# A change to a kernel

A Trainium2 kernel in raw Bass. Each change is traced through the code before it is run; then its result is given, and at the end why.

## The inputs

From the reference program:

~~~python
D_MODEL = 1024
BATCH = 1
SEQ = 1024
DEPTH = 1
CHUNK = 64
HEAD_DIM = 64
A_Q_HEADS = 8
A_KV_HEADS = 2
A_GROUP = A_Q_HEADS // A_KV_HEADS
WINDOW = 128
WIN_CHUNKS = WINDOW // CHUNK
KEY_SPAN = WIN_CHUNKS * CHUNK
B_HEADS = 4
B_V_DIM = 2 * HEAD_DIM
Q_BLOCK = 128
D_FF = 4 * D_MODEL
PLE_DIM = 256
NUM_BUCKETS = 32
MAX_DISTANCE = 128
N_BIAS_HEADS = A_Q_HEADS + B_HEADS
A_Q_W = A_Q_HEADS * HEAD_DIM
A_KV_W = A_KV_HEADS * HEAD_DIM
B_QK_W = B_HEADS * 2 * HEAD_DIM
B_V_W = B_HEADS * B_V_DIM
IN_W = A_Q_W + 2 * A_KV_W + 2 * B_QK_W + B_V_W
MIX_W = A_Q_W + B_V_W
EPS = 1e-6
kernel_name = "hybrid_swa_sink_diffattn_block"
_drawn_inputs = setup_inputs
def setup_inputs(seed: int = 0) -> dict:
    key = jax.random.key(seed)
    ks = jax.random.split(key, 20)
    f32 = jnp.float32
    nrm = lambda k, shape, s: jax.random.normal(k, shape, f32) * s
    gain = lambda k, shape: 1.0 + 0.05 * jax.random.normal(k, shape, f32)
    return {
        "x": nrm(ks[0], (BATCH, SEQ, D_MODEL), 1.0),
        "p": nrm(ks[1], (DEPTH, BATCH, SEQ, PLE_DIM), 1.0),
        "attn_norm_g": gain(ks[2], (DEPTH, D_MODEL)),
        "w_in": nrm(ks[3], (DEPTH, D_MODEL, IN_W), D_MODEL ** -0.5),
        "rel_bias": nrm(ks[4], (NUM_BUCKETS, N_BIAS_HEADS), 0.5),
        "sinks": nrm(ks[5], (DEPTH, A_Q_HEADS), 1.0),
        "lam_q1": nrm(ks[6], (DEPTH, HEAD_DIM), 0.1),
        "lam_k1": nrm(ks[7], (DEPTH, HEAD_DIM), 0.1),
        "lam_q2": nrm(ks[8], (DEPTH, HEAD_DIM), 0.1),
        "lam_k2": nrm(ks[9], (DEPTH, HEAD_DIM), 0.1),
        "subln_g": gain(ks[10], (DEPTH, B_V_DIM)),
        "w_out": nrm(ks[11], (DEPTH, MIX_W, D_MODEL), MIX_W ** -0.5),
        "mlp_norm_g": gain(ks[12], (DEPTH, D_MODEL)),
        "w_up": nrm(ks[13], (DEPTH, D_MODEL, D_FF), D_MODEL ** -0.5),
        "w_down": nrm(ks[14], (DEPTH, D_FF, D_MODEL), D_FF ** -0.5),
        "ple_norm_g": gain(ks[15], (DEPTH, D_MODEL)),
        "w_ple_gate": nrm(ks[16], (DEPTH, D_MODEL, D_MODEL), D_MODEL ** -0.5),
        "w_ple_proj": nrm(ks[17], (DEPTH, PLE_DIM, D_MODEL), PLE_DIM ** -0.5),
        "final_norm_g": gain(ks[18], (D_MODEL,)),
    }
def setup_inputs(seed=0):
    import zlib
    import numpy as np
    out = dict(_drawn_inputs(seed))
    spreads = {}
    factors = {'sinks': 8.0, 'lam_q1': 104.816, 'lam_k2': 101.248, 'ple_norm_g': 23.09, 'lam_k1': 2.943}
    for name, (base, spread) in spreads.items():
        noise = np.random.default_rng([zlib.crc32(name.encode()), seed]).standard_normal(out[name].shape)
        drawn = base * np.exp(spread * noise) if base else spread * noise
        out[name] = __import__('jax').numpy.asarray(drawn.astype(out[name].dtype))
    for name, factor in factors.items():
        out[name] = (out[name] * factor).astype(out[name].dtype)
    return out
~~~

## The kernel

This version passes the check below. Parts that the changes do not touch are left out, as marked.

~~~python
from contextlib import ExitStack
import numpy as np
import concourse.bass as bass
from concourse import mybir
ALU = mybir.AluOpType
ACT = mybir.ActivationFunctionType
F32 = mybir.dt.float32
F32R = mybir.dt.float32r
AX_X = mybir.AxisListType.X
P = 128
T = 1024
D = 1024
DT = D // P
TT = T // P
HALF = T // 2
HD = 64
A_HEADS, B_HEADS = 8, 4
CHUNKS = 8
# ... lines 19 to 25 left out
N_SLOT = 2 * TT
# ... lines 27 to 34 left out
DONE0 = MLP0 - 2
ORDER = (0, 7, 1, 6, 2, 5, 3, 4)
B11, T1, T2, B22, T3, T4, B21 = range(7)
UP = (B11, T1, T2, B21, T3, B22, T4)
STREAMED = (B11, T1, B21, B22, T4)
# ... lines 40 to 75 left out
def pairs_of(c):
    y, x = (1, 0), (3, 2)
    for n in range(c + 1):
        a, third, b, d = (3, 0, 1, 2) if n == 0 else (y[0], y[1], x[0], x[1])
        x, y = (a, d), (third, b)
    return a, b, third, d
# ... lines 82 to 95 left out
def build(nc, x, p, attn_norm_g, w_in, rel_bias, sinks, lam_q1, lam_k1, lam_q2, lam_k2, subln_g, w_out,
          mlp_norm_g, w_up, w_down, ple_norm_g, w_gate, w_ple, final_norm_g, onehot, out):
    ctx = ExitStack()
    with ctx:
# ... lines 100 to 104 left out
        def at(name, shape, dtype, offset):
            return nc.alloc_sbuf_tensor_at(name, shape, dtype, offset=offset)
        def sem(name):
            return ctx.enter_context(nc.semaphore(name))
        KB_ = 1024
        a_u = area(64 * KB_)
        a_h = area(36 * KB_)
        a_z = area(68 * KB_)
        a_ring = area(24 * KB_)
        a_rstd = area(4 * KB_)
        a_acc = area(4 * KB_)
        a_sq = area(4 * KB_)
# ... lines 117 to 123 stand in the diff
        h = at("h", [P, DT * T], F32, a_h)
        k_b = [at(f"k_b{s}", [P, T], F32, a_h + 8 * s * KB_) for s in range(2)]
# ... lines 126 to 142 left out
        at_a = [at("at_a0", [P, T], F32, a_z + 52 * KB_), at("at_a1", [P, T], F32, a_z + 40 * KB_)]
        bias_a = at("bias_a", [P, A_HEADS * 256], F32, a_z + 60 * KB_)
        z_hi = at("z_hi", [P, DT * T], F32R, a_z)
# ... lines 146 to 153 stand in the diff
        p_raw = at("p_raw", [P, TT * PLE], F32, a_z + 52 * KB_)
        pw_raw = at("pw_raw", [P, 4 * P], F32, a_z + 60 * KB_)
        temp = [at("temp0", [P, T], F32, a_z + 64 * KB_), at("temp1", [P, T], F32, a_h + 32 * KB_)]
        y_out = at("y_out", [P, TT * D], F32, a_z)
        w_raw = at("w_raw", [P, 2 * D], F32, a_ring)
        raw_x = [at("raw_x0", [P, D], F32, a_acc), at("raw_x1", [P, D], F32, a_sq)]
# ... lines 160 to 170 left out
        def small(name, n, parts=P):
            return at(name, [parts, n], F32, area((4 * n + 31) // 32 * 32))
# ... lines 173 to 183 left out
        ssq, mean = small("ssq", 8), small("mean", 8)
        ssq_b = small("ssq_b", 16)
        rs8 = small("rs8", 8)
# ... lines 187 to 197 stand in the diff
            return bank((4, 6, 0, 2, 4, 6, 4, 6)[t], 2)
        def keys_b(k):
# ... lines 200 to 218 left out
        blk_done = sem("blk_done")
# ... lines 220 to 235 left out
        mean_ok, pow_ok = sem("mean_ok"), sem("pow_ok")
# ... lines 237 to 250 left out
        a_s, a_r, a_k, a_n, a_m = sem("a_s"), sem("a_r"), sem("a_k"), sem("a_n"), sem("a_m")
        a_e, a_d, a_rd, a_nr = sem("a_e"), sem("a_d"), sem("a_rd"), sem("a_nr")
        a_t, a_at, a_o = sem("a_t"), sem("a_at"), sem("a_o")
        a_hi, a_lo = sem("a_hi"), sem("a_lo")
        h_back, h_back2 = sem("h_back"), sem("h_back2")
# ... lines 256 to 262 stand in the diff
        raw_x_full = [sem("raw_x_full0"), sem("raw_x_full1")]
        up_copied, up_third, up_sum = sem("up_copied"), sem("up_third"), sem("up_sum")
        b11_hi, b21_hi, b12_ok, b22_hi = sem("b11_hi"), sem("b21_hi"), sem("b12_ok"), sem("b22_hi")
        sums_raw, sums_hi, sums_ready = sem("sums_raw"), sem("sums_hi"), sem("sums_ready")
        b11_lo, t_lo, b21_lo, b22_lo = sem("b11_lo"), sem("t_lo"), sem("b21_lo"), sem("b22_lo")
        lo_saved = [sem(f"lo_saved{n}") for n in range(len(STREAMED))]
# ... lines 269 to 286 left out
        def wait_taken(engine, name, half):
            engine.wait_ge(job_free[JOB_BANK[name, half]], JOB_TURN[name, half] + 1)
# ... lines 289 to 305 left out
        def up_product(c, n):
            return stage_block(2 * c, n)
# ... lines 308 to 311 left out
        def a22_slot(g):
            return (g // 2 + g) % 2
# ... lines 314 to 317 left out
        def up_hi_at(x):
            return (B11, B21, B22, T4, T1, T2, T3).index(x) * 2 * T
        def up_lo_at(c, x):
            if x in STREAMED:
                return stream(c, STREAMED.index(x)) % 2 * 2 * T
            return {T2: 2, T3: 3}[x] * 2 * T
        def down_bank(c, n, i):
            a, b, third, d = pairs_of(c)
            pair = ((a, d), (third, b))[n % 2][i // 2]
# ... lines 327 to 332 stand in the diff
        win_v, wout_v, wgate_v = kview(w_in), kview(w_out), kview(w_gate)
        wup_v, wdown_v, wple_v = kview(w_up), kview(w_down), kview(w_ple)
        wout_a = w_out.rearrange("(k p) n -> p k n", p=HD)
        @block.sync
        def _(sp):
            def raw(s):
# ... lines 339 to 377 left out
            for c in range(4):
                h0 = 4 * (c % 2) + 2 * (c // 2)
# ... lines 380 to 422 left out
            def load_part(dst, full, g, kk, cols):
                c = g // 2
                if g % 2 == 0:
                    src = wup_v[:, 4 * kk:4 * kk + 4, c * HALF + cols * 256:c * HALF + (cols + 1) * 256]
                    sp.dma_start(dst.rearrange("p (k m) -> p k m", m=256), src).then_inc(full, 32)
                else:
                    src = wdown_v[:, 4 * c + 2 * kk:4 * c + 2 * kk + 2, cols * HALF:(cols + 1) * HALF]
                    sp.dma_start(dst.rearrange("p (k m) -> p k m", m=HALF), src).then_inc(full, 32)
            def load_a11(g):
                load_part(w_raw[:, 0:D], raw_full[0], g, 0, 0)
            def load_a21(g):
                load_part(w_raw[:, D:2 * D], raw_full[1], g, 0, 1)
# ... lines 435 to 441 stand in the diff
                m = stream(c, i)
                sp.dma_start(up_lo[:, m % 2 * 2 * T:(m % 2 + 1) * 2 * T].bitcast(F32), lo_save[i]).then_inc(lo_in[m % 2], 16)
            for j in range(DT):
# ... lines 445 to 450 stand in the diff
                    sp.wait_ge(b11_lo, 4)
                    save_lo(0, up_lo[:, 0:2 * T])
            sp.wait_ge(lo_done, OUT1 + 7)
# ... lines 454 to 464 stand in the diff
                g = 2 * c
                if c:
                    sp.wait_ge(blk_done, up_product(c, 0) + 1 - DONE0)
                    load_lo(c, 2)
                sp.wait_ge(s_pool, 2 * g + 2)
                sp.wait_ge(s_dve, 2 * g + 2)
# ... lines 471 to 473 left out
                if c:
                    sp.wait_ge(blk_done, up_product(c, 1) + 1 - DONE0)
                    load_lo(c, 3)
                else:
# ... lines 478 to 483 stand in the diff
                sp.wait_ge(blk_done, up_product(c, 3) + 1 - DONE0)
                if c == 0:
                    sp.wait_ge(lo_saved[2], 16)
                    sp.wait_ge(lo_saved[4], 16)
                load_lo(c, 4)
                sp.wait_ge(lo_done, up_product(c, 6) + 1)
                load_a12(g + 1)
                sp.wait_ge(blk_done, up_product(c, 5) + 1 - DONE0)
                if c == 0:
                    for n in (0, 1, 3):
                        sp.wait_ge(lo_saved[n], 16)
# ... lines 495 to 535 left out
            for t in range(TT - 1):
# ... lines 537 to 540 left out
                sp.dma_start(out[0, t * P:(t + 1) * P, :], y_out[:, t * D:(t + 1) * D]).then_inc(y_out_sp, 16)
            sp.wait_ge(y_out_sp, 16 * (TT - 1))
        @block.gpsimd
        def _(pool):
            def split_lo(b, s):
                pool.wait_ge(hi_done, b + 1)
                nc.gpsimd.tensor_tensor(w_lo[:, s * D:(s + 1) * D], w_raw[:, s * D:(s + 1) * D],
                                        w_hi[:, s * D:(s + 1) * D].bitcast(F32), ALU.subtract).then_inc(lo_done, 1)
            nc.gpsimd.memset(ident[:, :], 0.0).then_inc(gpool, 1)
            pool.wait_ge(gpool, 1)
            nc.gpsimd.affine_select(out=ident[:, :], in_=ident[:, :], compare_op=ALU.not_equal, fill=1.0, base=0,
# ... lines 552 to 558 stand in the diff
                                        u_tokens(u_hi, t).bitcast(F32), ALU.subtract).then_inc(x_lo, 1)
            def root(n):
                pool.wait_ge(mean_ok, n)
                nc.gpsimd.tensor_tensor(rs8[:, :], mean[:, :], mhalf[:, :], ALU.pow).then_inc(pow_ok, 1)
# ... lines 563 to 620 left out
            slot = [w_raw[:, 0:D], w_raw[:, D:2 * D]]
            def raw_lo(b, raw):
                s = b % 2
                pool.wait_ge(hi_done, b + 1)
                nc.gpsimd.tensor_tensor(w_lo[:, s * D:(s + 1) * D], raw, w_hi[:, s * D:(s + 1) * D].bitcast(F32),
                                        ALU.subtract).then_inc(lo_done, 1)
            def sum_s2(g):
                pool.wait_ge(s_dve, 2 * g + 1)
                pool.wait_ge(lo_done, stage_block(g, 0) + 1)
                nc.gpsimd.tensor_tensor(slot[0], s_sum[:, :], slot[0], ALU.subtract).then_inc(s_pool, 1)
            def sum_s4(g):
# ... lines 632 to 638 stand in the diff
                    split_lo(OUT1 + j + 2, j % 2)
                elif j == DT - 2:
                    raw_lo(MLP0, slot[0])
# ... lines 642 to 645 left out
            def square(b, j, n, clears):
                pool.wait_ge(ps_free, DT + j + 1)
                pool.wait_ge(sq_ok, DT + n + clears)
                hj = h[:, bass.ds(j * T, T)]
                nc.gpsimd.tensor_tensor(sqt[:, :], hj, hj, ALU.mult).then_inc(sq_t, 1)
                pool.wait_ge(sq_t, DT + n + 1)
                nc.gpsimd.tensor_tensor(acc[:, :], acc[:, :], sqt[:, :], ALU.add).then_inc(sq_ok, 1)
# ... lines 653 to 662 stand in the diff
                    raw_lo(up_product(c, 1), s_sum[:, :])
                raw_lo(up_product(c, 2), slot[0])
                if c:
                    sum_s4(g)
                    raw_lo(up_product(c, 3), a12[:, :])
# ... lines 668 to 674 stand in the diff
                raw_lo(up_product(c, 6), a22[:, :])
                if c == CHUNKS - 1:
                    break
                g += 1
                a22, a12 = raw_x[a22_slot(g)], raw_x[1 - a22_slot(g)]
# ... lines 680 to 722 left out
        def _(act):
# ... lines 724 to 727 left out
            slot = [w_raw[:, 0:D], w_raw[:, D:2 * D]]
# ... lines 729 to 878 left out
            for v in range(N_SLOT):
                step_a(v)
            def gained_piece(x, i, j, half):
# ... lines 882 to 895 stand in the diff
            def first_hi(b, raw):
                s = b % 2
                act.wait_ge(job_done, block_end(b - 2))
                nc.scalar.copy(w_hi[:, s * D:(s + 1) * D], raw).then_inc(hi_done, 1)
            square_half(DT - 1)
            act.wait_ge(a_o, N_SLOT)
            act.wait_ge(sp_lo, 2 * B_HEADS)
            for i in range(4):
                gained_piece(B11, i, i, 0).then_inc(b11_hi, 1)
            early_hi(OUT1 + 2)
            for i in range(4):
                gained_piece(B21, i, i + 4, 0).then_inc(b21_hi, 1)
            for n, j in enumerate(OUT_ORDER):
                if n and n < DT - 2:
                    early_hi(OUT1 + n + 2)
                elif n == DT - 2:
                    act.wait_ge(raw_full[0], raw_count(0))
                    first_hi(MLP0, slot[0])
# ... lines 914 to 940 stand in the diff
                if c:
                    act.wait_ge(dn_free, 32 * (c - 1) + 30)
                    nc.scalar.copy(bank(2 * b, 2), bank(2 * a, 2)).then_inc(up_copied, 1)
                else:
                    nc.scalar.copy(bank(2 * a, 2), bank(2 * b, 2)).then_inc(up_copied, 1)
            def copy_third(c):
                _, _, third, _ = pairs_of(c)
                act.wait_ge(blk_done, up_product(c, 1) + 1 - DONE0)
                nc.scalar.copy(block_raw[RAW[T4]][:, :], bank(2 * third, 2)).then_inc(up_third, 1)
            for c in range(CHUNKS):
                g = 2 * c
                a22, a12 = a22_slot(g), 1 - a22_slot(g)
                last = c == CHUNKS - 1
                if c:
# ... lines 955 to 991 stand in the diff
                                     scale=g_col[:, 16 + e:17 + e]).then_inc(act_hi, 1)
            def square_tile(e):
                act.wait_ge(sq_ok, 2 * DT + 2 + e)
                nc.scalar.activation(sqt[:, :], h[:, e * T:(e + 1) * T], ACT.Square).then_inc(sq_t, 1)
# ... lines 996 to 1054 left out
        def _(pe):
# ... lines 1056 to 1325 left out
            def sums(n, bank_, squares, missing=0):
                pe.wait_ge(sq_ok, (DT + 1) * n + DT - missing)
# ... lines 1328 to 1332 left out
            def step(o, w0, s, xh, xl, first, last, onto=False):
                wh, wl = w_hi[:, s * D + w0:s * D + w0 + P], w_lo[:, s * D + w0:s * D + w0 + P]
                for m, (w, xx) in enumerate(((wh, xh), (wh, xl), (wl, xh))):
                    mm = nc.tensor.matmul(o, w, xx, start=(first and m == 0), stop=(last and m == 2),
                                          skip_group_check=onto)
# ... lines 1338 to 1343 stand in the diff
                    return
                i = STREAMED.index(x)
                m = stream(c, i)
# ... lines 1347 to 1353 stand in the diff
                o = (b if c == 0 else a, third, b, a, b, d, b)[n]
                s = up_product(c, n) % 2
                pe.wait_ge(lo_done, up_product(c, n) + 1)
# ... lines 1357 to 1370 left out
                if 1 in tiles:
                    mm.then_inc(blk_done, 1)
            def products(c, n):
                b = product(c, n)
                x = (B11, T1, T2, B22, T3, T4, B21)[n]
                xh, xl = block_hi[n % 3], block_lo[RAW[x] if n else B11_LO]
                pe.wait_ge(lo_done, b + 1)
# ... lines 1378 to 1384 stand in the diff
                        pe.wait_ge(dn_free, 32 * c + 16 + 2 * i + 2)
                    for kk in range(2):
                        mm = step(down_bank(c, n, i), kk * HALF + i * P, b % 2, xh[:, half_of(kk)], xl[:, half_of(kk)],
                                  n in (0, 1, 5, 6) and kk == 0, kk == 1, n in (2, 3, 4))
                    mm.then_inc(p_done if i < 3 else blk_done, 1)
            def last_tile(e, row, halves, kks=range(2)):
                b = product(CHUNKS - 1, e // 2)
                hi = ((block_hi[0], block_hi[2]), (block_lo[RAW[T1]], block_hi[1]))[row]
                lo = ((block_lo[B11_LO], block_lo[B12_RAW]), (block_lo[RAW[B21]], block_lo[RAW[B22]]))[row]
                for half in halves:
                    for kk in kks:
                        k = 2 * row + kk
                        mm = step(bank(2 * (e % 4) + half), k * 2 * P + e % 2 * P, b % 2, hi[half][:, half_of(kk)],
                                  lo[half][:, half_of(kk)], k == 0, k == 3)
                return mm
# ... lines 1400 to 1405 stand in the diff
                        spread(2, 4)
                        up_products(c, n, range(1, 2))
                    else:
                        up_products(c, n)
                if c < CHUNKS - 1:
                    for n in range(7):
                        products(c, n)
# ... lines 1413 to 1419 stand in the diff
            for e in range(2):
                last_tile(e, 1, range(1)).then_inc(blk_done if e else p_done, 1)
            for e in range(2, DT):
# ... lines 1423 to 1429 stand in the diff
                last_tile(e, 1, range(2)).then_inc(blk_done if e % 2 else p_done, 1)
# ... lines 1431 to 1501 left out
        def _(dve):
# ... lines 1503 to 1623 left out
            def lo_a(v):
                j0 = 2 * (v % 2)
                hi, lo = u_tokens(u_hi, v // 2, j0, j0 + 2), u_tokens(u_lo, v // 2, j0, j0 + 2)
# ... lines 1627 to 1741 left out
            def gained_lo(j, g0, n):
                dve.wait_ge(act_hi, n + 1)
                nc.vector.scalar_tensor_tensor(out=z_lo[:, bass.ds(j * T, T)], in0=h[:, bass.ds(j * T, T)],
                                               scalar=g_col[:, bass.ds(g0 + j, 1)],
                                               in1=z_hi[:, bass.ds(j * T, T)].bitcast(F32), op0=ALU.mult,
                                               op1=ALU.subtract).then_inc(act_ok, 1)
# ... lines 1748 to 1752 left out
            def gained_rest(x, i, j, half, out_at, hi_ok, n, out_ok):
                o = up_hi_at(x) + i * HALF
                dve.wait_ge(hi_ok, n)
                nc.vector.scalar_tensor_tensor(out=up_lo[:, out_at:out_at + HALF],
# ... lines 1757 to 1789 stand in the diff
                dve.wait_ge(raw_full[1], raw_count(g))
                dve.wait_ge(raw_x_full[x], 32 * (g + 1))
                if g:
                    dve.wait_ge(lo_done, stage_block(g - 1, 5 if g % 2 else 3) + 1)
                nc.vector.tensor_tensor(s_sum[:, :], w_raw[:, D:2 * D], raw_x[x][:, :], ALU.add).then_inc(s_dve, 1)
            def sum_s3(g):
                dve.wait_ge(s_pool, 2 * g + 1)
                dve.wait_ge(s_dve, 2 * g + 1)
                nc.vector.tensor_tensor(w_raw[:, D:2 * D], raw_x[a22_slot(g)][:, :], w_raw[:, 0:D],
                                        ALU.subtract).then_inc(s_dve, 1)
            take_out(DT - 1, 0)
            for i in range(4):
# ... lines 1802 to 1814 stand in the diff
                                               scalar=g_col[:, bass.ds(g0 + j, 1)],
                                               in1=z_hi[:, bass.ds(j * T, T)].bitcast(F32), op0=ALU.mult,
                                               op1=ALU.subtract).then_inc(act_ok, 1)
            def first_blocks():
                dve.wait_ge(blk_done, up_product(0, 0) + 1 - DONE0)
                dve.wait_ge(lo_saved[0], 16)
                for i in range(4):
                    gained_rest(B21, i, i + 4, 0, i * HALF, b21_hi, i + 1, b21_lo)
                dve.wait_ge(blk_done, up_product(0, 1) + 1 - DONE0)
                dve.wait_ge(lo_saved[1], 16)
                for i in range(4):
                    gained_rest(B22, i, i + 4, 1, 2 * T + i * HALF, b22_hi, i + 1, b22_lo)
            def plus_third(c, to, n):
                a, b, third, d = pairs_of(c)
                dve.wait_ge(blk_done, up_product(c, n) + 1 - DONE0)
                dve.wait_ge(up_third, c + 1)
                if c:
                    dve.wait_ge(dn_free, 32 * c)
# ... lines 1833 to 1857 stand in the diff
                    if i < 3:
                        dve.wait_ge(p_done, 21 * c + 3 * n + i + 1)
                    else:
                        dve.wait_ge(blk_done, product(c, n) + 1 - DONE0)
# ... lines 1862 to 1866 left out
                    low, high = h[:, i * T:(i + 1) * T], h[:, (i + 4) * T:(i + 5) * T]
                    if n in (0, 6):
                        to = [low[:, half_of(0)]]
                    elif n in (2, 3):
                        to = [low[:, half_of(1)]]
                    elif n == 1:
                        to = [high[:, half_of(1)]]
                    elif n == 5:
                        to = [high[:, half_of(0)]]
                    else:
# ... lines 1877 to 1883 stand in the diff
                last = c == CHUNKS - 1
# ... lines 1885 to 1889 left out
                dve.wait_ge(blk_done, up_product(c, 3) + 1 - DONE0)
# ... lines 1891 to 1895 left out
                plus_third(c, third, 4)
                dve.wait_ge(up_sum, 2 * c + 2)
# ... lines 1898 to 1932 stand in the diff
                gather(c, 4)
                sum_s1(g + 2)
# ... lines 1935 to 2017 left out
~~~

## The check

Each version is built for the chip and then run in the instruction-level simulator with its race detector on. The run must end, and the outputs must be finite and agree with the reference within bounds. A version can fail by a data race, a semaphore race, a deadlock, NaN or inf, wrong values, a read of memory that it has not written, or a refusal by the build. The simulator fills memory that was never written with NaN and refuses most reads of bytes that still belong to an earlier tile.

## Change 1, to the kernel above

~~~diff
--- before.py
+++ after.py
@@ -117,7 +117,6 @@
         u_hi = [at(f"u_hi{r}", [P, DT * HALF], F32R, a_u + 32 * r * KB_) for r in range(2)]
         u_lo = [at(f"u_lo{r}", [P, DT * HALF], F32R, a_u + (32 * r + 16) * KB_) for r in range(2)]
         up_lo = at("up_lo", [P, 4 * 2 * T], F32R, a_u)
-        t_raw = [[at(f"t_raw{x}_{i}", [P, HALF], F32, a_u + (8 * x + 2 * i) * KB_) for i in range(4)] for x in (1, 2, 3)]
         z_lo = at("z_lo", [P, DT * T], F32R, a_u)
         block_lo = [at(f"block_lo{n}", [P, T], F32R, a_u + (32 + 4 * n) * KB_) for n in range(8)]
         block_raw = [at(f"block_raw{n}", [P, T], F32, a_u + (32 + 4 * n) * KB_) for n in range(8)]
@@ -146,8 +145,7 @@
         up_hi = at("up_hi", [P, 7 * 2 * T], F32R, a_z)
         block_hi = [at(f"block_hi{n}", [P, T], F32R, a_z + (56 + 4 * n) * KB_) for n in range(3)]
         t4_lo = at("t4_lo", [P, 2 * T], F32R, a_z + 56 * KB_)
-        t4_raw = [at(f"t4_raw{i}", [P, HALF], F32, a_z + (56 + 2 * i) * KB_) for i in range(4)]
-        b12_raw = [at(f"b12_raw{n}", [P, HALF], F32, a_z + (64 + 2 * n) * KB_) for n in range(2)]
+        first_a12 = at("first_a12", [P, D], F32, a_z + 64 * KB_)
         s_sum = at("s_sum", [P, D], F32, a_h + 32 * KB_)
         ple_hi = at("ple_hi", [P, 2 * T + 4 * P], F32R, a_z + 32 * KB_)
         ple_lo = at("ple_lo", [P, 2 * T + 4 * P], F32R, a_z + 42 * KB_)
@@ -187,11 +185,12 @@
         mean_b = small("mean_b", 8)
         rs_b = small("rs_b", 8)
         mhalf, gb = small("mhalf", 8), small("gb", 1)
-        mone = small("mone", 8)
         assert base[0] <= nc.sbuf_usable_end, base[0] - nc.sbuf_usable_end
         ps = ctx.enter_context(nc.psum_tensor("ps", [P, 8 * 512], F32))
         def bank(b, n=1):
             return ps[:, 512 * b:512 * (b + n)]
+        def b12_bank(i):
+            return bank((2, 3, 2, 5)[i])
         def y_banks(t):
             return bank((0, 4, 2)[t % 3], 2)
         def x_banks(t):
@@ -256,7 +255,6 @@
         act_hi, act_ok = sem("act_hi"), sem("act_ok")
         sq_t, sq_ok = sem("sq_t"), sem("sq_ok")
         z_pos, z_sq = sem("z_pos"), sem("z_sq")
-        mone_ok = sem("mone_ok")
         t_ok, s_dve, s_pool = sem("t_ok"), sem("s_dve"), sem("s_pool")
         op_hi, op_lo = sem("op_hi"), sem("op_lo")
         p_done, dn_free = sem("p_done"), sem("dn_free")
@@ -327,6 +325,9 @@
             return bank(2 * pair + i % 2)
         RAW = {B11: 0, T3: 1, B22: 2, B21: 3, T1: 4, T2: 5, T4: 6}
         B12_RAW, B11_LO = 1, 7
+        T_BANK = {T1: 0, T2: 1, T3: 4, T4: 5}
+        T_ORDER = (T1, T3, T2, T4)
+        r11, r12, r22, r21 = (block_raw[n] for n in (RAW[B11], B12_RAW, RAW[B22], RAW[B21]))
         LAST = 7 * (CHUNKS - 1)
         def kview(w):
             return w.rearrange("(k p) n -> p k n", p=P)
@@ -435,7 +436,8 @@
             def load_a22(g):
                 load_part(raw_x[a22_slot(g)][:, :], raw_x_full[a22_slot(g)], g, 1, 1)
             def load_a12(g):
-                load_part(raw_x[1 - a22_slot(g)][:, :], raw_x_full[1 - a22_slot(g)], g, 1, 0)
+                to = raw_x[1 - a22_slot(g)] if g else first_a12
+                load_part(to[:, :], raw_x_full[1 - a22_slot(g)], g, 1, 0)
             def save_lo(i, src):
                 sp.dma_start(lo_save[i], src.bitcast(F32)).then_inc(lo_saved[i], 16)
             def load_lo(c, i):
@@ -445,6 +447,8 @@
                 load_out(j, 0)
             sp.wait_ge(b_m, 2 * N_UNIT)
             load_a22(0)
+            sp.wait_ge(a_m, N_SLOT)
+            load_a12(0)
             for i, j in enumerate(OUT_ORDER):
                 load_out(j, 1, OUT1 + i)
                 if i == 4:
@@ -454,11 +458,10 @@
             load_a11(0)
             sp.wait_ge(lo_done, OUT1 + 8)
             load_a21(0)
+            sp.wait_ge(t_lo, 13)
+            save_lo(1, up_lo[:, 2 * T:4 * T])
             sp.wait_ge(t_lo, 16)
-            save_lo(1, up_lo[:, 2 * T:4 * T])
             save_lo(4, t4_lo[:, :])
-            sp.wait_ge(sq_ok, 2 * DT + 1)
-            load_a12(0)
             sp.wait_ge(b21_lo, 4)
             save_lo(2, up_lo[:, 0:2 * T])
             for c in range(CHUNKS):
@@ -478,6 +481,8 @@
                     sp.wait_ge(b22_lo, 4)
                     save_lo(3, up_lo[:, 2 * T:4 * T])
                 sp.wait_ge(lo_done, up_product(c, 3) + 1)
+                if c == 0:
+                    sp.wait_ge(sq_ok, 2 * DT + 1)
                 load_a22(g + 1)
                 sp.wait_ge(lo_done, up_product(c, 4) + 1)
                 load_a21(g + 1)
@@ -552,7 +557,6 @@
                                     pattern=[[-1, P]], channel_multiplier=1).then_inc(const_ok, 1)
             nc.gpsimd.memset(ones[:, :], 1.0).then_inc(const_ok, 1)
             nc.gpsimd.memset(mhalf[:, :], -0.5).then_inc(const_ok, 1)
-            nc.gpsimd.memset(mone[:, :], -1.0).then_inc(mone_ok, 1)
             for t in range(0, TT, 2):
                 pool.wait_ge(x_hi, t + 1)
                 nc.gpsimd.tensor_tensor(u_tokens(u_lo, t), temp[0][:, :].rearrange("p (j t) -> p j t", t=P),
@@ -632,7 +636,8 @@
                 x = 1 - a22_slot(g)
                 pool.wait_ge(raw_x_full[x], 32 * (g + 1))
                 pool.wait_ge(lo_done, stage_block(g, 2) + 1)
-                nc.gpsimd.tensor_tensor(s_sum[:, :], raw_x[x][:, :], slot[0], ALU.subtract).then_inc(s_pool, 1)
+                a12 = raw_x[x] if g else first_a12
+                nc.gpsimd.tensor_tensor(s_sum[:, :], a12[:, :], slot[0], ALU.subtract).then_inc(s_pool, 1)
             add_square(DT - 1)
             for j in range(DT):
                 if j < DT - 2:
@@ -653,10 +658,9 @@
             def clear_acc(stats):
                 pool.wait_ge(stat, stats)
                 nc.gpsimd.memset(acc[:, :], 0.0).then_inc(sq_ok, 1)
-            pool.wait_ge(mone_ok, 1)
             for c in range(CHUNKS):
                 g = 2 * c
-                a22, a12 = raw_x[a22_slot(g)], raw_x[1 - a22_slot(g)]
+                a22, a12 = raw_x[a22_slot(g)], raw_x[1 - a22_slot(g)] if c else first_a12
                 if c:
                     raw_lo(up_product(c, 0), slot[0])
                     sum_s2(g)
@@ -668,7 +672,7 @@
                 else:
                     raw_lo(up_product(c, 3), a12[:, :])
                     pool.wait_ge(mean_ok, 2)
-                    nc.gpsimd.tensor_tensor(rs8[:, :], mean[:, :], mone[:, :], ALU.pow).then_inc(pow_ok, 1)
+                    nc.gpsimd.tensor_tensor(rs8[:, :], mean[:, :], mhalf[:, :], ALU.pow).then_inc(pow_ok, 1)
                     sum_s4(g)
                 raw_lo(up_product(c, 4), slot[1])
                 raw_lo(up_product(c, 5), s_sum[:, :])
@@ -882,14 +886,11 @@
                 o = up_hi_at(x) + i * HALF
                 return nc.scalar.activation(up_hi[:, o:o + HALF], h[:, j * T + half * HALF:j * T + (half + 1) * HALF],
                                             ACT.Copy, scale=g_col[:, 8 + j:9 + j])
-            def t_pieces(i):
-                act.wait_ge(sums_raw, 4 * i + 3)
-                for x, raw in zip((T1, T2, T3), t_raw):
-                    o = up_hi_at(x) + i * HALF
-                    nc.scalar.copy(up_hi[:, o:o + HALF], raw[i][:, :]).then_inc(sums_hi, 1)
-                o = up_hi_at(T4) + i * HALF
-                act.wait_ge(sums_raw, 4 * i + 4)
-                nc.scalar.copy(up_hi[:, o:o + HALF], t4_raw[i][:, :]).then_inc(sums_hi, 1)
+            def t_piece(i, n):
+                x = T_ORDER[n]
+                o = up_hi_at(x) + i * HALF
+                act.wait_ge(sums_raw, 4 * i + n + 1)
+                nc.scalar.copy(up_hi[:, o:o + HALF], bank(T_BANK[x])).then_inc(sums_hi, 1)
             def slot_hi(b, s, n):
                 act.wait_ge(raw_full[s], raw_count(n))
                 raw_hi(b, slot[s])
@@ -914,27 +915,41 @@
                 elif n == DT - 1:
                     act.wait_ge(s_dve, 1)
                     first_hi(MLP0 + 1, s_sum[:, :])
+                if n % 2 == 0 and n:
+                    for m in range(1, 4):
+                        t_piece(n // 2 - 1, m)
                 wait_taken(act, f"O{j}", 1)
                 if n % 2 == 0:
                     if j >= 2:
-                        act.wait_ge(sums_raw, 4 * (j - 2) + 3)
-                    nc.scalar.activation(b12_raw[j % 2][:, :], h[:, j * T + HALF:(j + 1) * T], ACT.Copy,
+                        act.wait_ge(sums_raw, 4 * (j - 2) + 4)
+                        act.wait_ge(t_lo, 4 * (j - 1))
+                    nc.scalar.activation(b12_bank(j), h[:, j * T + HALF:(j + 1) * T], ACT.Copy,
                                          scale=g_col[:, 8 + j:9 + j]).then_inc(b12_ok, 1)
                 else:
                     gained_piece(B22, j - 4, j, 1).then_inc(b22_hi, 1)
                 square_half(DT + n)
-                if n % 2:
-                    t_pieces(j - 4)
+                if n % 2 == 0:
+                    t_piece(j, 0)
+            for m in range(1, 4):
+                t_piece(3, m)
             def sum_hi(b, raw, ready, n):
                 act.wait_ge(ready, n)
                 raw_hi(b, raw)
             def round_block(dst, raw, ready, n):
                 act.wait_ge(ready, n)
-                nc.scalar.copy(dst[:, :], raw[:, :]).then_inc(op_hi, 1)
+                nc.scalar.copy(dst[:, :], raw).then_inc(op_hi, 1)
+            def square_hidden(c, m, raw, to):
+                act.wait_ge(z_pos, 4 * c + m + 1)
+                nc.scalar.activation(to, raw[:, :], ACT.Square).then_inc(z_sq, 1)
             def round_down(c, n, ready, count):
                 if n >= 3:
                     act.wait_ge(blk_done, product(c, n - 3) + 1 - DONE0)
-                round_block(block_hi[n % 3], block_raw[RAW[(B11, T1, T2, B22, T3, T4, B21)[n]]], ready, count)
+                _, _, third, d = pairs_of(c)
+                if n in (1, 2):
+                    raw = bank(2 * (d if n == 1 else third), 2)
+                else:
+                    raw = block_raw[RAW[(B11, T1, T2, B22, T3, T4, B21)[n]]][:, :]
+                round_block(block_hi[n % 3], raw, ready, count)
             def copy_first(c):
                 a, b, _, _ = pairs_of(c)
                 act.wait_ge(blk_done, up_product(c, 0) + 1 - DONE0)
@@ -955,37 +970,44 @@
                     sum_hi(up_product(c, 1), s_sum[:, :], s_dve, 2 * g + 1)
                 copy_first(c)
                 sum_hi(up_product(c, 2), slot[0], s_pool, 2 * g + 1)
-                sum_hi(up_product(c, 3), raw_x[a12][:, :], raw_x_full[a12], 32 * (g + 1))
+                sum_hi(up_product(c, 3), (raw_x[a12] if c else first_a12)[:, :], raw_x_full[a12], 32 * (g + 1))
                 copy_third(c)
+                sum_hi(up_product(c, 4), slot[1], s_dve, 2 * g + 2)
                 if c == 0:
                     take_rstd(2, 4)
-                sum_hi(up_product(c, 4), slot[1], s_dve, 2 * g + 2)
                 sum_hi(up_product(c, 5), s_sum[:, :], s_pool, 2 * g + 2)
+                square_hidden(c, 0, r11, r11[:, :])
                 round_down(c, 0, z_sq, 4 * c + 1)
                 sum_hi(up_product(c, 6), raw_x[a22][:, :], raw_x_full[a22], 32 * (g + 1))
+                square_hidden(c, 1, r22, r22[:, :])
                 if last:
                     break
                 g += 1
                 a22, a12 = a22_slot(g), 1 - a22_slot(g)
                 slot_hi(product(c, 0), 0, g)
-                round_down(c, 1, t_ok, 4 * c + 1)
+                _, _, _, d = pairs_of(c)
+                square_hidden(c, 2, r12, bank(2 * d, 2))
+                round_down(c, 1, t_ok, 4 * c + 2)
                 sum_hi(product(c, 1), s_sum[:, :], s_dve, 2 * g + 1)
-                round_down(c, 2, t_ok, 4 * c + 2)
+                round_down(c, 2, t_ok, 4 * c + 3)
+                square_hidden(c, 3, r21, r21[:, :])
                 sum_hi(product(c, 2), slot[0], s_pool, 2 * g + 1)
                 round_down(c, 3, z_sq, 4 * c + 2)
                 sum_hi(product(c, 3), s_sum[:, :], s_pool, 2 * g + 2)
-                round_down(c, 4, t_ok, 4 * c + 4)
+                round_down(c, 4, t_ok, 4 * c + 1)
                 sum_hi(product(c, 4), slot[1], s_dve, 2 * g + 2)
-                round_down(c, 5, t_ok, 4 * c + 3)
+                round_down(c, 5, t_ok, 4 * c + 4)
                 sum_hi(product(c, 5), raw_x[a22][:, :], raw_x_full[a22], 32 * (g + 1))
                 round_down(c, 6, z_sq, 4 * c + 4)
                 sum_hi(product(c, 6), raw_x[a12][:, :], raw_x_full[a12], 32 * (g + 1))
                 slot_hi(up_product(c + 1, 0), 0, g + 1)
-            round_block(block_hi[1], block_raw[RAW[B22]], z_sq, 4 * CHUNKS - 2)
+            round_block(block_hi[1], r22[:, :], z_sq, 4 * CHUNKS - 2)
             slot_hi(product(CHUNKS - 1, 0), 0, LAST_STAGE)
-            round_block(block_hi[2], block_raw[B12_RAW], z_sq, 4 * CHUNKS - 1)
+            square_hidden(CHUNKS - 1, 2, r12, r12[:, :])
+            round_block(block_hi[2], r12[:, :], z_sq, 4 * CHUNKS - 1)
             slot_hi(product(CHUNKS - 1, 1), 1, LAST_STAGE)
-            round_block(block_lo[RAW[T1]], block_raw[RAW[B21]], z_sq, 4 * CHUNKS)
+            square_hidden(CHUNKS - 1, 3, r21, r21[:, :])
+            round_block(block_lo[RAW[T1]], r21[:, :], z_sq, 4 * CHUNKS)
             def gained_hi(e):
                 act.wait_ge(ps_free, e + 1)
                 nc.scalar.activation(z_hi[:, e * T:(e + 1) * T], h[:, e * T:(e + 1) * T], ACT.Copy,
@@ -1338,6 +1360,8 @@
                 return mm
             def lo_ready(c, n):
                 x = UP[n]
+                if c == 0 and n == 0:
+                    pe.wait_ge(sums_raw, 10)
                 if x not in STREAMED:
                     if c == 0:
                         pe.wait_ge(t_lo, 16)
@@ -1347,7 +1371,7 @@
                 if m >= 4:
                     pe.wait_ge(lo_in[m % 2], stream_count(m))
                 else:
-                    pe.wait_ge((b11_lo, t_lo, b21_lo, b22_lo)[i], (4, 16, 4, 4)[i])
+                    pe.wait_ge((b11_lo, t_lo, b21_lo, b22_lo)[i], (4, 15, 4, 4)[i])
             def up_products(c, n, tiles=range(2)):
                 a, b, third, d = pairs_of(c)
                 x = UP[n]
@@ -1378,7 +1402,12 @@
                 pe.wait_ge(op_lo, 7 * c + n + 1)
                 for i in range(4):
                     if n < 2 and i in (0, 2):
-                        pe.wait_ge(z_sq, 4 * c + (1, 3, 2, 4)[2 * n + i // 2])
+                        if (n, i) == (0, 2):
+                            pe.wait_ge(op_lo, 7 * c + 2)
+                        elif (n, i) == (1, 0):
+                            pe.wait_ge(t_ok, 4 * c + 4)
+                        else:
+                            pe.wait_ge(z_pos, 4 * c + (1, 4)[n])
                     elif n in (2, 3, 4, 5):
                         pe.wait_ge(dn_free, 32 * c + 4 * (n - 2) + i + 1)
                     elif n == 6:
@@ -1400,6 +1429,7 @@
             for c in range(CHUNKS):
                 for n in range(7):
                     if (c, n) == (0, 2):
+                        pe.wait_ge(t_lo, 16)
                         sums(1, 5, acc_mlp)
                     if (c, n) == (0, 3):
                         up_products(c, n, range(1))
@@ -1413,7 +1443,7 @@
             pe.wait_ge(lo_done, product(CHUNKS - 1, 0) + 1)
             pe.wait_ge(op_lo, LAST + 3)
             for e in range(2):
-                pe.wait_ge(z_sq, 4 * (CHUNKS - 1) + 1 + e)
+                pe.wait_ge(z_pos, 4 * (CHUNKS - 1) + 1 + e)
                 last_tile(e, 0, range(2))
                 last_tile(e, 1, range(1, 2))
             pe.wait_ge(op_lo, LAST + 4)
@@ -1423,7 +1453,7 @@
                 if e % 2 == 0:
                     pe.wait_ge(lo_done, product(CHUNKS - 1, e // 2) + 1)
                 if e < 4:
-                    pe.wait_ge(z_sq, 4 * (CHUNKS - 1) + 1 + e)
+                    pe.wait_ge(z_pos, 4 * (CHUNKS - 1) + 1 + e)
                 else:
                     pe.wait_ge(ps_free, e - 3)
                 last_tile(e, 0, range(2))
@@ -1757,33 +1787,34 @@
                                                in0=h[:, j * T + half * HALF:j * T + (half + 1) * HALF],
                                                scalar=g_col[:, 8 + j:9 + j], in1=up_hi[:, o:o + HALF].bitcast(F32),
                                                op0=ALU.mult, op1=ALU.subtract).then_inc(out_ok, 1)
-            def token_sums(i):
-                t1, t2, t3 = (raw[i][:, :] for raw in t_raw)
+            def token_sum(i, n):
+                x = T_ORDER[n]
+                out = bank(T_BANK[x])
                 g0, g4 = g_col[:, 8 + i:9 + i], g_col[:, 12 + i:13 + i]
                 h0 = h[:, i * T:i * T + HALF]
                 h40, h41 = h[:, (i + 4) * T:(i + 4) * T + HALF], h[:, (i + 4) * T + HALF:(i + 5) * T]
-                dve.wait_ge(b12_ok, i + 1)
-                b12 = b12_raw[i % 2][:, :]
-                nc.vector.scalar_tensor_tensor(out=t1, in0=h0, scalar=g0, in1=b12, op0=ALU.mult,
-                                               op1=ALU.subtract).then_inc(sums_raw, 1)
-                nc.vector.scalar_tensor_tensor(out=t3, in0=h41, scalar=g4, in1=b12, op0=ALU.mult,
-                                               op1=ALU.subtract).then_inc(sums_raw, 1)
-                dve.wait_ge(sums_raw, 4 * i + 1)
-                nc.vector.scalar_tensor_tensor(out=t2, in0=h41, scalar=g4, in1=t1, op0=ALU.mult,
-                                               op1=ALU.add).then_inc(sums_raw, 1)
-                dve.wait_ge(sums_raw, 4 * i + 3)
-                nc.vector.scalar_tensor_tensor(out=t4_raw[i][:, :], in0=h40, scalar=g4, in1=t2,
-                                               op0=ALU.mult, op1=ALU.subtract).then_inc(sums_raw, 1)
-            def sums_rest(i):
-                dve.wait_ge(sums_raw, 4 * i + 4)
-                for n, (x, raw) in enumerate(zip((T1, T2, T3), t_raw)):
-                    o, to = up_hi_at(x) + i * HALF, (n + 1) * 2 * T + i * HALF
-                    dve.wait_ge(sums_hi, 4 * i + n + 1)
-                    nc.vector.tensor_tensor(up_lo[:, to:to + HALF], raw[i][:, :], up_hi[:, o:o + HALF].bitcast(F32),
-                                            ALU.subtract).then_inc(t_lo, 1)
-                o = up_hi_at(T4) + i * HALF
-                dve.wait_ge(sums_hi, 4 * i + 4)
-                nc.vector.tensor_tensor(t4_lo[:, i * HALF:(i + 1) * HALF], t4_raw[i][:, :],
+                if x == T1:
+                    in0, g, in1, op = h0, g0, b12_bank(i), ALU.subtract
+                    dve.wait_ge(b12_ok, i + 1)
+                    if i:
+                        dve.wait_ge(sums_raw, 4 * i)
+                        dve.wait_ge(t_lo, 4 * i)
+                elif x == T3:
+                    in0, g, in1, op = h41, g4, b12_bank(i), ALU.subtract
+                elif x == T2:
+                    in0, g, in1, op = h41, g4, bank(T_BANK[T1]), ALU.add
+                else:
+                    in0, g, in1, op = h40, g4, bank(T_BANK[T2]), ALU.subtract
+                    dve.wait_ge(sums_raw, 4 * i + 3)
+                nc.vector.scalar_tensor_tensor(out=out, in0=in0, scalar=g, in1=in1, op0=ALU.mult,
+                                               op1=op).then_inc(sums_raw, 1)
+            def sum_rest(i, n):
+                x = T_ORDER[n]
+                o = up_hi_at(x) + i * HALF
+                to = (up_lo_at(0, x) if x != T4 else 0) + i * HALF
+                dve.wait_ge(sums_raw, 4 * i + n + 1)
+                dve.wait_ge(sums_hi, 4 * i + n + 1)
+                nc.vector.tensor_tensor((t4_lo if x == T4 else up_lo)[:, to:to + HALF], bank(T_BANK[x]),
                                         up_hi[:, o:o + HALF].bitcast(F32), ALU.subtract).then_inc(t_lo, 1)
             def sum_s1(g):
                 x = a22_slot(g)
@@ -1802,13 +1833,18 @@
                 gained_rest(B11, i, i, 0, i * HALF, b11_hi, i + 1, b11_lo)
             dve.wait_ge(h_back2, 32)
             for n, j in enumerate(OUT_ORDER):
-                if n == DT - 1:
-                    sum_s1(0)
                 take_out(j, 1)
-                if n % 2:
-                    wait_taken(dve, f"O{j}", 1)
-                    token_sums(j - 4)
-                    sums_rest(j - 4)
+                wait_taken(dve, f"O{j}", 1)
+                if n % 2 == 0:
+                    token_sum(j, 0)
+                    sum_rest(j, 0)
+                    if n == DT - 2:
+                        sum_s1(0)
+                else:
+                    for m in range(1, 4):
+                        token_sum(j - 4, m)
+                    for m in range(1, 4):
+                        sum_rest(j - 4, m)
             def gained_lo(j, g0, n):
                 dve.wait_ge(act_hi, n + 1)
                 nc.vector.scalar_tensor_tensor(out=z_lo[:, bass.ds(j * T, T)], in0=h[:, bass.ds(j * T, T)],
@@ -1833,25 +1869,21 @@
                 nc.vector.tensor_tensor(bank(2 * to, 2), bank(2 * b, 2), block_raw[RAW[T4]][:, :], ALU.subtract
                                         ).then_inc(up_sum, 1)
             def hidden(c, m, pair, half, raw):
-                n = 4 * c + m
                 z = bank(2 * pair, 2).rearrange("p (i t) -> p i t", t=HALF)
                 to = raw[:, :].rearrange("p (i t) -> p i t", t=HALF)
                 r = rstd[:, half_of(half)].unsqueeze(1).to_broadcast([P, 2, HALF])
                 nc.vector.scalar_tensor_tensor(out=to, in0=z, scalar=0.0, in1=r, op0=ALU.max,
                                                op1=ALU.mult).then_inc(z_pos, 1)
-                dve.wait_ge(z_pos, n + 1)
-                nc.vector.scalar_tensor_tensor(out=to, in0=z, scalar=0.0, in1=to, op0=ALU.max,
-                                               op1=ALU.mult).then_inc(z_sq, 1)
             def rest(count, lo, raw, hi):
                 dve.wait_ge(op_hi, count)
-                nc.vector.tensor_tensor(block_lo[lo][:, :], block_raw[raw][:, :], hi[:, :].bitcast(F32),
-                                        ALU.subtract).then_inc(op_lo, 1)
+                nc.vector.tensor_tensor(block_lo[lo][:, :], raw, hi[:, :].bitcast(F32), ALU.subtract).then_inc(op_lo, 1)
             def rest_of(c, n):
+                _, _, third, d = pairs_of(c)
                 x = RAW[(B11, T1, T2, B22, T3, T4, B21)[n]]
-                rest(7 * c + n + 1, B11_LO if n == 0 else x, x, block_hi[n % 3])
-            def block_sum(to, low, high, op=ALU.subtract):
-                nc.vector.tensor_tensor(block_raw[to][:, :], block_raw[low][:, :], block_raw[high][:, :],
-                                        op).then_inc(t_ok, 1)
+                raw = bank(2 * (d if n == 1 else third), 2) if n in (1, 2) else block_raw[x][:, :]
+                rest(7 * c + n + 1, B11_LO if n == 0 else x, raw, block_hi[n % 3])
+            def block_sum(to, low, high):
+                nc.vector.tensor_tensor(to, low, high, ALU.subtract).then_inc(t_ok, 1)
             def gather(c, n):
                 d0 = 32 * c + 4 * n if n < 5 else 32 * c + 4 * n + 4
                 for i in range(4):
@@ -1877,7 +1909,6 @@
                         to = [high[:, half_of(0)], high[:, half_of(1)]]
                     for hq in to:
                         nc.vector.tensor_tensor(hq, o, hq, ALU.add).then_inc(dn_free, 1)
-            r11, r12, r22, r21 = (block_raw[n] for n in (RAW[B11], B12_RAW, RAW[B22], RAW[B21]))
             for c in range(CHUNKS):
                 a, b, third, d = pairs_of(c)
                 g = 2 * c
@@ -1898,35 +1929,37 @@
                 hidden(c, 1, third, 1, r22)
                 if last:
                     dve.wait_ge(z_sq, 4 * c + 2)
-                    rest(LAST + 2, RAW[B22], RAW[B22], block_hi[1])
+                    rest(LAST + 2, RAW[B22], r22[:, :], block_hi[1])
                 dve.wait_ge(blk_done, up_product(c, 5) + 1 - DONE0)
                 hidden(c, 2, d, 1, r12)
                 dve.wait_ge(z_sq, 4 * c + 3)
                 if last:
-                    rest(LAST + 3, B12_RAW, B12_RAW, block_hi[2])
-                else:
-                    block_sum(RAW[T1], B12_RAW, RAW[B11])
-                    dve.wait_ge(t_ok, 4 * c + 1)
-                    block_sum(RAW[T2], RAW[B22], RAW[T1])
+                    rest(LAST + 3, B12_RAW, r12[:, :], block_hi[2])
+                    dve.wait_ge(blk_done, up_product(c, 6) + 1 - DONE0)
+                    hidden(c, 3, b, 0, r21)
+                    dve.wait_ge(z_sq, 4 * c + 4)
+                    rest(LAST + 4, RAW[B21], r21[:, :], block_lo[RAW[T1]])
+                    break
+                d2, third2 = bank(2 * d, 2), bank(2 * third, 2)
+                block_sum(block_raw[RAW[T3]][:, :], r22[:, :], d2)
+                dve.wait_ge(t_ok, 4 * c + 1)
+                block_sum(d2, d2, r11[:, :])
+                dve.wait_ge(t_ok, 4 * c + 2)
+                block_sum(third2, r22[:, :], d2)
+                rest_of(c, 1)
                 dve.wait_ge(blk_done, up_product(c, 6) + 1 - DONE0)
                 hidden(c, 3, b, 0, r21)
-                dve.wait_ge(z_sq, 4 * c + 4)
-                if last:
-                    rest(LAST + 4, RAW[B21], RAW[B21], block_lo[RAW[T1]])
-                    break
-                dve.wait_ge(t_ok, 4 * c + 2)
-                rest_of(c, 1)
-                block_sum(RAW[T4], RAW[B21], RAW[T2])
                 dve.wait_ge(t_ok, 4 * c + 3)
                 rest_of(c, 2)
+                dve.wait_ge(z_sq, 4 * c + 4)
+                block_sum(block_raw[RAW[T4]][:, :], r21[:, :], third2)
                 gather(c, 0)
-                block_sum(RAW[T3], RAW[B22], B12_RAW)
-                dve.wait_ge(t_ok, 4 * c + 4)
                 rest_of(c, 3)
                 sum_s3(g + 1)
                 gather(c, 1)
                 rest_of(c, 4)
                 gather(c, 2)
+                dve.wait_ge(t_ok, 4 * c + 4)
                 rest_of(c, 5)
                 gather(c, 3)
                 rest_of(c, 6)
~~~

### Trace

1. Hunks in order.
- `t_raw`, `t4_raw` and `b12_raw` go. `first_a12` appears at a_z+64K, 4 KiB.
- `mone` and `mone_ok` go. `b12_bank(i)` = banks 2,3,2,5 and `T_BANK` = 0,1,4,5 appear, with `T_ORDER` T1,T3,T2,T4.
- SP: `load_a12(0)` moves behind `a_m`. The T1 save waits `t_lo` 13. `load_a22(1)` gains `sq_ok` 2*DT+1.
- Pool: stage 0 reads `first_a12`. The second power becomes `mhalf`.
- ACT: `t_piece` copies from PSUM, and `square_hidden` takes over squaring. `round_down` reads PSUM for T1 and T2, and `take_rstd` moves.
- PE: waits change to `sums_raw` 10, `t_lo` 15/16, `op_lo`, `t_ok` and `z_pos`.
- DVE: `token_sum`, `sum_rest`, single-step `hidden` and reordered block sums.

2. Arithmetic. The old form was relu(z)·r·relu(z) with r = mean^-1. The new one is (relu(z)·r)² with r = mean^-0.5, which is equal. T3 = B22−B12, T1 = B12−B11, T2 = B22−T1, T4 = B21−T2 match the old sums. The `t_ok` numbers are now T3=1, T1=2, T2=3, T4=4, and `round_down` uses 2, 3, 1, 4 for T1, T2, T3, T4. These agree.

3. `first_a12` (64K–68K) overlaps `bias_a` (60K–68K), `temp[0]` and `block_hi[2]` (64K–68K).
- The load waits `a_m` N_SLOT. Whether that is the last bias read lies in omitted lines.
- The later writer of `block_hi[2]` is `round_down(0, 2)`. ACT has by then passed `sum_hi(5)`, which waits `s_pool` 2, the increment of `sum_s4(0)`. Pool's `raw_lo(3)` precedes that, so this side closes.

4. `raw_x[1]` at c=0. `load_a22(1)` writes slot 1, the `sqt` area, and waits `sq_ok` 17: a clear and sixteen squares. PE's `sums(1, ...)` waits 9+8 = 17 too. `raw_x_full[1]` goes 32 then 64. Could the second load reach the semaphore before Pool's wait for 32? SP waits `s_pool` 2 at the top of c=0, after `sum_s4(0)`, so no.

5. Output loop; the omitted `OUT_ORDER` is implied by `j` and `j - 4` to be 0,4,1,5,2,6,3,7.
- n=0: ACT writes b12(0) to bank 2, DVE writes T1 to bank 0 (`sums_raw` 1), ACT `t_piece(0,0)` gives `sums_hi` 1, and DVE's rest gives `t_lo` 1.
- n=1: DVE takes O4, then issues T3, T2, T4 (`sums_raw` 4) and waits `sums_hi` 2, which ACT gives at n=2 after `early_hi(OUT1+4)`. That needs job OUT1+2; outputs 0 and 4 are already taken and its weights were prepared earlier. No cycle shows.
- n=6: `first_hi(MLP0)` needs job OUT1+6, with outputs through n=5 already taken.
- n=7: ACT waits `s_dve` 1, and `sum_s1(0)` now runs at n=6 after `sum_rest(3,0)`, whose `sums_hi` 13 comes from ACT at the end of n=6. Closed.

6. Bank 5 reuse. b12(3) overwrites T4 of i=2, last read by `sum_rest(2,3)` with `t_lo` 12, but ACT waits only `t_lo` 4*(3-1) = 8. Is this a race? ACT also executes `wait_taken(act, "O3", 1)`. DVE's `take_out(3,1)` stands after `sum_rest(2,3)` on its queue, and the Trainium skill's VectorE page describes the next op starting only once the pipe empties, with its warning directed at reads of fresh writes. Here the hazard is an old read before a foreign write, so the taken output covers it. Bank 2 for b12(2) is covered by `sums_raw` 4.

7. RAW in PSUM sums. T2 reads T1 after `sum_rest(i,0)` waited `sums_raw` 4i+1. T4 waits 4i+3. At i=3, T4 writes bank 5 after T1 and T3 have consumed b12(3). Each instruction has one PSUM input and fp32 output, which is legal. T1 of the next i waits `t_lo` 4i.

8. PE against these banks. `pairs_of(0)` gives a=3, b=1, third=0, d=2.
- Up product 0 writes banks 2,3, last read at `sums_raw` 10 (T3 of i=2). Exact.
- Product 1 writes banks 0,1, last rest T2 = `t_lo` 15. T4's token read of bank 1 is earlier on DVE.
- `sums` uses bank 5 after `t_lo` 16.
- The T1 save needs the 13th rest, and it waits 13.

9. Two engines in one bank. After `sums_raw` 4i+3 ACT's T2 `t_piece` reads bank 1 while DVE's T4 sum also reads bank 1. Similarly, after `t_ok` 4c+2 ACT's `round_down(c, 1)` reads d2 while DVE forms `third2` from d2. Nothing orders these pairs. The Trainium skill's PSUM page says read with read in one bank and quadrant raises a collision on silicon. No write is involved, so no byte race follows. Whether the simulator's detector counts read against read is not shown, and this stays the open risk.

10. Chunk loop, c=0 and middle.
- `square_hidden` order r11, r22, r12, r21 with `z_pos` 4c+1..4 matches the `hidden` calls.
- r12's square goes to bank pair d after `z_pos` 4c+3, when z there is consumed. DVE waits `z_sq` 4c+3 before T3 overwrites `block_raw[1]`.
- `rest_of(c,0)` writes block 7, leaving r11 for T1. `rest_of(c,3)` destroys r22 after T3 and T2 have read it.
- T4 waits `z_sq` 4c+4, after ACT's `round_down(c, 2)`.

11. Product banks. Product 0 takes pair a after `z_pos` 4c+1, then d after `op_lo` 7c+2, where both ACT and DVE have read T1. Product 1 takes third after `t_ok` 4c+4; `rest_of(c, 2)` precedes that sum on DVE. It takes b after `z_pos` 4c+4. DVE reaches `op_lo` 7c+2 and `t_ok` 4c+4 before `gather(c, 0)`, so PE and DVE do not wait in a ring.

12. `take_rstd(2, 4)` after `sum_hi(4)`. That copy needs `s_dve` 2, from `sum_s3(0)`, whose printed waits are stage sums only. Up product 5 writes banks 4,5 after `lo_done`, which follows ACT's `sum_hi(5)`, after the bank 5 read. Its exact place on DVE is omitted.

13. Last chunk, c=7. r12 is squared in place, the break skips block sums, and `round_block` waits `z_sq` 30, 31, 32. `last_tile` waits `z_pos` 29+e, the old mapping. Closed.

14. Weighing. No certain fault was met. The riskiest new access is b12(3) into bank 5, closed by `wait_taken(act, f"O{j}", 1)`. The main doubts are read-read sharing of banks 1 and d, then the omitted meaning of `a_m`. The forecast is a pass, with a data race as the likeliest alternative.

Verdict before the run: it passes the check (chance of passing: 69 in 100).

### Result

The version failed with a data race.

~~~text
PsumBankConflict: PSUM bank conflict (core 0): Activation READ(ps) and the earlier DVE READ(ps) both use PSUM bank 1, partitions 0-31, and nothing orders them: the earlier instruction is DVE instruction #445 and engine Activation is only synchronized with DVE instructions through #444.
Prior Instruction I-9830 : DVE TensorScalarPtr wait:S[sums_raw]>=3 out=[dt.float32@ps_set+2560:[[4096, 128], [1, 512]]] in=[dt.float32@h_71_set+4096:[[8192, 128], [1, 512]], dt.float32@g_col_137_set+12:[[33, 128], [1, 1]], dt.float32@ps_set+512:[[4096, 128], [1, 512]]] op0=AluOpType.mult reverse0=False op1=AluOpType.subtract reverse1=False apply_transpose=False is_tensor_scalar_addr=False is_scalar_tensor_tensor=True is_tensor_tensor_scan=False negate_second_output=False  update:S[sums_raw]++1
Current Instruction I-1958 : ACT TensorCopy wait:S[sums_raw]>=3 out=[dt.float32r@up_hi_107_set+10240:[[14336, 128], [1, 512]]] in=[dt.float32@ps_set+512:[[4096, 128], [1, 512]]]  update:S[sums_hi]++1
~~~

## Trying a fix

Step 9 found it: with i=0, ACT's `t_piece(0, 2)` reads bank 1 at `sums_raw` 3, unordered with DVE #445, T4's sum. ACT needs count 4i+4. The second pair named there needs `t_ok` 4c+3 before `round_down(c, 1)`. Neither DVE sum waits for those copies.

~~~diff
--- before.py
+++ after.py
@@ -890,5 +890,5 @@
                 x = T_ORDER[n]
                 o = up_hi_at(x) + i * HALF
-                act.wait_ge(sums_raw, 4 * i + n + 1)
+                act.wait_ge(sums_raw, 4 * i + (1, 2, 4, 4)[n])
                 nc.scalar.copy(up_hi[:, o:o + HALF], bank(T_BANK[x])).then_inc(sums_hi, 1)
             def slot_hi(b, s, n):
@@ -988,5 +988,5 @@
                 _, _, _, d = pairs_of(c)
                 square_hidden(c, 2, r12, bank(2 * d, 2))
-                round_down(c, 1, t_ok, 4 * c + 2)
+                round_down(c, 1, t_ok, 4 * c + 3)
                 sum_hi(product(c, 1), s_sum[:, :], s_dve, 2 * g + 1)
                 round_down(c, 2, t_ok, 4 * c + 3)
~~~

Each ACT read now follows the DVE sum that shares its bank, and the later DVE rests already wait `sums_hi` or `op_hi`. T4 and `third2` wait only on earlier DVE sums, so the higher counts add no ring. T1's copy is ordered by `sum_rest(i, 0)`, and T2's by `z_sq` 4c+4. What remains is a fault further on that the first conflict hid: the left-out output-job banks, or the place of `take_rstd(2, 4)`. Chance of passing: 80 in 100.

The patched version failed with a data race.

~~~text
RaceCondition: Single-core race (core 0)
WRITE(block_hi0_108) without proper synchronization with prior op READ(t4_lo_111) that updates lo_saved4 to 16, but this WRITE only waited on lo_saved4 >= 0. The prior op is SDMA packets on HWDGE queue of SP (qSPDynamicHW) engines 0,1,2,3,4,5,6,7,8,9,10,11,12,13,14,15 (#143 on engine 0).
Prior Instruction I-360 :  SP DMACopy wait:S[t_lo]>=16 out=[dt.float32@lo_save4_set:[[2048, 128], [1, 2048]]] in=[dt.float32@t4_lo_111_set:[[2048, 128], [1, 2048]]] queue=qSPDynamicHW mode=Copy oob_is_err=True cce_op=AluOpType.bypass single_packet=False ant_dge_precooked=True  update:S[lo_saved4]+=16
Current Instruction I-2055 : ACT TensorCopy wait:S[z_sq]>=1 out=[dt.float32r@block_hi0_108_set:[[1024, 128], [1, 1024]]] in=[dt.float32@block_raw0_63_set:[[1024, 128], [1, 1024]]]  update:S[op_hi]++1
~~~

### A second try, on top of the first

The bank conflict is gone; this race, hidden behind it, now shows. SP's `save_lo(4, t4_lo[:, :])` reads a_z+56K to 64K. ACT's `round_down(0, 0)` writes `block_hi[0]`, a_z+56K to 60K, knowing only `z_sq` 1 and nothing of `lo_saved[4]`. Before the change `load_a12(0)` was issued behind that save. A ring orders a later write after an earlier read, and ACT took that load's `raw_x_full` at `sum_hi(up_product(c, 3), ...)`, so likely this covered the save. Moving the load ahead removed the cover; the load waits left on ACT before the rounding belong to earlier DMAs. ACT must wait for the save itself, 16, at c=0. `block_hi[1]`, over the other half, is written later on ACT. Saves 0 and 1 have waits on DVE, saves 2 and 3 on SP.

~~~diff
--- before.py
+++ after.py
@@ -978,4 +978,6 @@
                 sum_hi(up_product(c, 5), s_sum[:, :], s_pool, 2 * g + 2)
                 square_hidden(c, 0, r11, r11[:, :])
+                if c == 0:
+                    act.wait_ge(lo_saved[4], 16)
                 round_down(c, 0, z_sq, 4 * c + 1)
                 sum_hi(up_product(c, 6), raw_x[a22][:, :], raw_x_full[a22], 32 * (g + 1))
~~~

The count 16 means that every packet of the save has landed, so both `block_hi` writes follow its reads. `lo_saved[4]` is raised only once, so no later increment can disturb the wait. The save waits only `t_lo` 16, reached before the MLP chunks, and nothing ahead of it on SP needs this rounding, so no ring forms. The risk left is another fault in chunk 0 or later, such as an order that the moved load or `take_rstd(2, 4)` supplied in left-out lines. Chance of passing: 80 in 100.

The patched version passed the check.

The run confirms both patches together: the bank conflict and the `lo_saved[4]` race are gone, though the patched version was not run on a chip. It cures the faults. It gives up T2's copy overlapping T4's sum, and `round_down(c, 1)` overlapping the sum into `third2`. The `t_ok` 4c+3 hunk was tested by no run alone. That `load_a12(0)` had covered the save is, as the try said, only likely.

## Why change 1 failed

The deciding rule, from the PSUM page of the Trainium skill, is that two engines on one bank and quadrant need an order, read against read included. Before the change T1 to T4 lay in SBUF, `t_raw` and `t4_raw`, and the block sums in `block_raw`, where no bank rule applies.

The second fault has its own rule: bytes that a DMA reads may be overwritten only after an order behind that read. Its completion count gives one, as does the completion of a later DMA whose writes follow in the same rings. For a DMA on SP's queue, a semaphore between compute engines gives none unless its chain passes through one of these.

A chip could be harmed too if the two PSUM reads overlapped: that page measured ScalarE read with VectorE read raising `PSUM_COLLISION` (status 1004), with mostly wrong data read. This kernel was not run there.

The trace in hindsight. Step 9 found the deciding pair but did not count it as a fault. It wrote "Nothing orders these pairs", then "No write is involved, so no byte race follows". That sentence is true of bytes but does not clear the pairs. The step reported that the page counts read with read as a collision, yet it left open whether the simulator's detector does. The equal waits, `4 * i + 3` on DVE and `4 * i + n + 1` = 3 at i = 0 on ACT, showed before the run that neither read waits for the other.

Step 14 went wrong. It wrote "No certain fault was met" and put a bank 5 reuse first, although an unordered pair on every round had been written down. The twin on d2, also in step 9, breaks the same rule; the patched version orders it as well.

The race of the second run went unseen. Step 3 traced only `block_hi[2]`, step 1 noted that `load_a12(0)` had moved, and no step asked what its old place behind `save_lo(4, t4_lo[:, :])` had ordered for `block_hi[0]`.

Step 6's bank 5 argument rests on DVE finishing an earlier read before a later op starts. No run reported that reuse, but the page cited there gives held conditions that the step did not check, so the argument remains weaker than stated.

To carry over. When intermediates move from SBUF to PSUM, list for each bank and quadrant the PE, ACT and DVE accesses, and require a chain of waits between any two from different engines, even where both only read. When a DMA moves ahead of another in its queue, look for the overwrites that its old place had ordered.
